# A change to a kernel

A Trainium2 kernel in raw Bass. Each change is traced through the code before it is run; then its result is given, and at the end why.

## The inputs

From the reference program:

~~~python
D_MODEL = 1024
BATCH = 1
SEQ = 128
DEPTH = 2
DEC_BATCH = 1
DEC_SEQ = 256
PAST_LEN = 128
GRID_W = 64
MIX_WIDTH = D_MODEL
GM_HEADS = 4
GM_HEAD_DIM = 64
GM_WIDTH = GM_HEADS * GM_HEAD_DIM
CHUNK = 128
HY_WIDTH = MIX_WIDTH // 4
HY_ORDER = 2
HY_SHORT = 3
HY_EMB_DIM = 33
HY_FILTER_HIDDEN = 64
HY_DECAY_TARGET = 1e-2
HY_DECAY_PCT_SHORT = 0.3
HY_DECAY_PCT_LONG = 1.5
MLA_NOPE = 64
MLA_ROPE = 32
MLA_V = 64
MLA_WIDTH = MIX_WIDTH - GM_WIDTH - HY_WIDTH
MLA_HEADS = MLA_WIDTH // MLA_V
MLA_Q_LORA = D_MODEL // 4
MLA_KV_LORA = D_MODEL // 8
ROPE_THETA = 10000.0
Q_BLOCK = 128
SPLIT_SIZES = (GM_WIDTH, GM_WIDTH, 3 * HY_WIDTH, MLA_Q_LORA, MLA_KV_LORA, MLA_ROPE)
SPLIT_POINTS = tuple(int(s) for s in np.cumsum(SPLIT_SIZES)[:-1])
IN_COLS = sum(SPLIT_SIZES)
MOE_GROUPS = 4
MOE_EXPERTS_PER_GROUP = 8
MOE_N_EXPERTS = MOE_GROUPS * MOE_EXPERTS_PER_GROUP
MOE_TOP_K = 2
MOE_D_EXPERT = 256
ALPHA = (2.0 * DEPTH) ** 0.25
BETA = (8.0 * DEPTH) ** -0.25
LN_EPS = 1e-5
~~~

The reference program's inputs, by name, type and shape:

~~~text
x_prompt: float32 [1, 128, 1024]
x_sample: float32 [1, 256, 1024]
c: float32 [1, 1024]
cache_ckv: float32 [1, 2, 128, 128]
cache_kpe: float32 [1, 2, 128, 32]
c_ctx: float32 [1024]
ln_in_g: float32 [1024]
ln_in_b: float32 [1024]
w_mod: float32 [2, 1024, 6144]
b_mod: float32 [2, 6144]
w_in: float32 [2, 1024, 1696]
gm_ln_g: float32 [2, 256]
gm_ln_b: float32 [2, 256]
gm_ws: float32 [2, 4, 128, 128]
gm_bs: float32 [2, 4, 128]
hy_conv_w: float32 [2, 3, 768]
hy_conv_b: float32 [2, 768]
hy_f_w1: float32 [2, 33, 64]
hy_f_b1: float32 [2, 64]
hy_f_w2: float32 [2, 64, 64]
hy_f_b2: float32 [2, 64]
hy_f_w3: float32 [2, 64, 1024]
hy_f_freq: float32 [2, 2, 64]
hy_bias: float32 [2, 2, 256]
mla_gq: float32 [2, 256]
mla_gkv: float32 [2, 128]
mla_wuq: float32 [2, 256, 768]
mla_wukv: float32 [2, 128, 1024]
w_out: float32 [2, 1024, 1024]
ln1_g: float32 [2, 1024]
ln1_b: float32 [2, 1024]
ln2_g: float32 [2, 1024]
ln2_b: float32 [2, 1024]
moe_w_gr: float32 [2, 1024, 4]
moe_b_gr: float32 [2, 4]
moe_w_er: float32 [2, 1024, 4, 8]
moe_b_er: float32 [2, 4, 8]
moe_w_gate: float32 [2, 32, 1024, 256]
moe_w_up: float32 [2, 32, 1024, 256]
moe_w_down: float32 [2, 32, 256, 1024]
~~~

## The kernel

This version passes the check below. Parts that the changes do not touch are left out, as marked.

~~~python
from contextlib import ExitStack
import math
import numpy as np
import concourse.bass as bass
from concourse import mybir
F32 = mybir.dt.float32
F32R = mybir.dt.float32r
I32 = mybir.dt.int32
ACT = mybir.ActivationFunctionType
ALU = mybir.AluOpType
AX = mybir.AxisListType
P = 128
D = 1024
K8 = D // P
DEPTH = 2
TT = 3
TOK = TT * P
# ... lines 18 to 20 left out
HEADS = 8
QK = 96
ROPE = 32
CH = 256
FH = 64
EMB = 33
MLA_COLS = 416
GROUPS = 4
EPG = 8
# ... lines 30 to 34 left out
MOD_CHUNKS = 6 * D // 256
MOD_GROUP = 8
MOD_GROUPS = DEPTH * MOD_CHUNKS // MOD_GROUP
IN_CHUNKS = ((0, 256), (256, 256), (512, 256), (768, 256), (1024, 256), (1280, 144), (1424, 136), (1560, 136))
OUT_CHUNKS = 4
MOE_CHUNKS = GROUPS * EPG * 3
ALPHA = (2.0 * DEPTH) ** 0.25
# ... lines 42 to 48 stand in the diff
PI_SAFE = 3.1415925
BIG = 1.0e30
C_ID, C_TRI, C_ONE, C_IOTA = 0, 128, 256, 384
# ... lines 52 to 56 left out
DFT_COLS = 2560
A_U = 4 * D
A_MLA = A_U + 2304
A_UTOK = A_MLA + TT * MLA_COLS
A_DFT = A_UTOK + TT * CH
ARENA = 2 * D + 2 * SPLIT * CHUNK
# ... lines 63 to 80 stand in the diff
    h=3, hT_raw=8, hT=8, uv=3, hy=3, mla=3,
    zc=6, gm_var=1, gm_std=1, vh=1, s_raw=2, a=1, aT_raw=2, aT=2,
    rms_ss=1, rms_var=1, rms_std=1, mla_n=1, wuq_sw=1, latT_raw=4, latT=4,
# ... lines 84 to 89 left out
def pos(kind, e, experts):
    if kind == "D":
# ... lines 92 to 95 left out
PAIR = 2 * EPG
# ... lines 97 to 99 left out
def build(nc, a, outs):
    ctx = ExitStack()
    def sb(name, shape, dt=F32):
        return ctx.enter_context(nc.sbuf_tensor(name, shape, dt))
    def sem(name):
        return ctx.enter_context(nc.semaphore(name))
    ps = [ctx.enter_context(nc.psum_tensor(f"bank{i}", [P, 512], F32)) for i in range(8)]
# ... lines 107 to 109 left out
    act_t = sb("act_t", [P, K8, TOK])
# ... lines 111 to 114 left out
    lnr = sb("lnr", [P, 2, D])
    region_k = sb("region_k", [P, 4096])
    region_k_at = nc.sbuf_base - 4 * 4096
    region_s = sb("region_s", [P, TT * D])
    region_q = sb("region_q", [P, HEADS * TOK])
    region_q_at = nc.sbuf_base - 4 * HEADS * TOK
    region_v = sb("region_v", [P, 2048])
    region_v_at = nc.sbuf_base - 4 * 2048
    region_u = arena[:, A_U:A_U + 2304]
    mla = arena[:, A_MLA:A_MLA + TT * MLA_COLS].rearrange("p (t n) -> p t n", t=TT)
    utok = arena[:, A_UTOK:A_UTOK + TT * CH].rearrange("p (t n) -> p t n", t=TT)
# ... lines 126 to 133 stand in the diff
    rows = sb("rows", [P, 932])
    cols = sb("cols", [P, 32])
    fw = sb("fw", [FH, DEPTH, 132])
    st = sb("st", [P, 128])
    xi = sb("xi", [P, 4], I32)
# ... lines 139 to 141 left out
    w_hi = nc.alloc_sbuf_tensor_at("w_hi", [P, SPLIT, CHUNK], F32R, offset=arena_at + 4 * 2 * D)
    w_lo = nc.alloc_sbuf_tensor_at("w_lo", [P, SPLIT, CHUNK], F32R, offset=arena_at + 4 * (2 * D + SPLIT * CHUNK))
    x_hi = nc.alloc_sbuf_tensor_at("x_hi", [P, 2, K8, P], F32R, offset=region_k_at)
    x_lo = nc.alloc_sbuf_tensor_at("x_lo", [P, 2, K8, P], F32R, offset=region_k_at + 4 * 2 * K8 * P)
# ... lines 146 to 151 stand in the diff
    zc = region_a[:, 0:6 * TOK].rearrange("p (c t) -> p c t", c=6)
    kT = region_k[:].rearrange("p (h t) -> p h t", h=HEADS)
    v_sb = region_v[:].rearrange("p (k n) -> p k n", k=4)
    spec = region_s[:].rearrange("p (b c n) -> p b c n", b=3, c=2)
    hy = region_q[:, 0:6 * 387].rearrange("p (c t) -> p c t", c=6)
    qT = region_q[:].rearrange("p (h t) -> p h t", h=HEADS)
# ... lines 158 to 161 left out
    yfre = region_v[:, 0:1536].rearrange("p (b c n) -> p b c n", b=3, c=2)
# ... lines 163 to 168 left out
    f_arg = region_u[0:FH, 0:384]
    f_n = region_u[0:FH, 384:768]
    hid1 = region_u[0:FH, 768:1152]
    hid2 = (region_u[0:FH, 1152:1536], ropeT[0:FH].rearrange("p c n -> p (c n)")[:, 0:TOK])
    zT = region_u[0:EMB, 1536:1920]
    rows_by_half = [r.rearrange("p (a d) -> p a d", a=3) for r in (act_t[:].rearrange("p k t -> p (k t)"), region_s[:])]
    next_lat_shift = wukv[:]
    spare = arena[:, 0:4 * D]
    cqT = spare[:, 2048:2816].rearrange("p (c t) -> p c t", c=2)
    ckvT = spare[:, 2816:3328]
    kpeb = spare[:, 3328:3712].rearrange("p (t n) -> p t n", t=4)
# ... lines 180 to 188 stand in the diff
    wslot = region_q[:, 2944:2960].rearrange("p (v n) -> p v n", n=8)
    ident = cst[:, C_ID:C_ID + P]
    tri = cst[:, C_TRI:C_TRI + P]
# ... lines 192 to 194 left out
    for name in ("x_in", "cond_in", "mlp_in", "taps_in", "cT", "mod_zero", "bmod_in", "mod_sum", "mod_out", "mod0_out",
                 "ln_var", "ln_std", "ln_scale", "normed", "pool_step", "x0", "chunk_done", "small_in", "cache_in",
# ... lines 197 to 202 left out
    e_extra = [{n: sem(f"x{l}_" + n) for n in MOE_NAMES} for l in range(DEPTH)]
    moe_full = [sem(f"moe_full{i}") for i in range(RING)]
    x_full = [[sem(f"x{l}_full{i}") for i in range(RING)] for l in range(DEPTH)]
    def at(name, l, i=None):
        return l * PER[name] + (PER[name] if i is None else i)
    mod_dram = nc.dram_tensor("mod_rows", (DEPTH, 2, 6 * D), F32, kind="Internal").ap()
# ... lines 209 to 212 left out
    def store_group(engine, g, done="mod_out"):
        engine.wait_ge(s["mod_sum"], g + 1)
        for c in range(2):
            dst = mod_rows(g // 3, c, g % 3 * 2, 2).rearrange("a b j n -> (a j) b n")
            src = mod_sums[c:P:32, g * 512:(g + 1) * 512]
            engine.dma_start(dst, src.rearrange("p (b n) -> p b n", n=64)).then_inc(s[done], 16)
    def norms(l, which, i=TT):
# ... lines 220 to 222 left out
    def fuse_rows(engine, link, three, shift_lat, tmp):
        for scale, shift in ((three[:, 1, :], three[:, 0, :]), (three[:, 2, :], shift_lat)):
            link(engine.tensor_scalar(scale, scale, 1.0, None, ALU.add))
            link(engine.tensor_tensor(tmp, scale, lnr[:, 1, :], ALU.mult))
            link(engine.tensor_tensor(shift, shift, tmp, ALU.add))
            link(engine.tensor_tensor(scale, scale, lnr[:, 0, :], ALU.mult))
    block = ctx.enter_context(nc.Block())
    @block.sync
    def _(sp):
        sp.dma_start(fw[:], a["fw"].rearrange("l p n -> p l n")).then_inc(s["mlp_in"], 16)
        sp.dma_start(zT, a["z_t"]).then_inc(s["mlp_in"], 16)
        sp.dma_start(craw[:, 0, :], a["c_ctx"].rearrange("(p k) -> p k", k=K8)).then_inc(s["cond_in"], 16)
        sp.dma_start(craw[:, 1, :], a["c"].rearrange("a (p k) -> p (a k)", k=K8)).then_inc(s["cond_in"], 16)
        def slot(n, cols, k):
            return ring[:, n % RING, 0:cols * k].rearrange("p (k n) -> p k n", k=k)
        for l in range(DEPTH):
# ... lines 239 to 242 left out
            for n in range(first, n1):
                kind, g, c = STREAM[n]
                if kind == "mod":
                    i = g * MOD_GROUP + c
                    wm = a["w_mod"][i // MOD_CHUNKS].rearrange("(p k) n -> p k n", k=K8)
                    dst, src = slot(n, 256, K8), wm[:, :, i % MOD_CHUNKS * 256:(i % MOD_CHUNKS + 1) * 256]
                elif kind == "in":
                    c0, width = IN_CHUNKS[c]
                    dst, src = slot(n, width, K8), wi[:, :, c0:c0 + width]
                else:
                    dst, src = slot(n, D, 2), wo[:, 2 * c:2 * c + 2, :]
                if n - RING >= first:
                    sp.wait_ge(s["chunk_done"], n - RING + 1)
                sp.dma_start(dst, src).then_inc(ring_full[n % RING], 16)
# ... lines 257 to 260 left out
            with sp.Fori(0, GROUPS // 2) as it:
                for i, (kind, e) in enumerate(order(PAIR)):
                    sp.wait_ge(e_main["lo"], it * (3 * PAIR) + (l * MOE_CHUNKS + i + 1))
                    sp.dma_start(ring[:, i % RING, :], expert(kind, it * PAIR + e)).then_inc(moe_full[i % RING], 16)
            sp.wait_ge(s["regs"], at("regs", l))
            extra = sp.value_load(xi[0:1, 0:1], min_val=0, max_val=EXTRA)
            def extra_loads(i):
                g = sp.value_load(xi[0:1, 1 + i:2 + i], min_val=0, max_val=GROUPS - 1)
                for j, (kind, e) in enumerate(order(EPG)):
                    if i == 0 and j < RING:
                        sp.wait_ge(e_main["lo"], (l + 1) * MOE_CHUNKS + j + 1)
                    sp.wait_ge(e_extra[l]["lo"], i * EPG * 3 + j + 1)
                    sp.dma_start(ring[:, j % RING, :], expert(kind, g * EPG + e)).then_inc(x_full[l][j % RING], 16)
            with sp.If(extra >= 1):
                extra_loads(0)
                with sp.If(extra >= 2):
                    extra_loads(1)
                    sp.wait_ge(e_extra[l]["lo"], RING + 2 * EPG * 3)
                sp.wait_ge(e_extra[l]["lo"], RING + EPG * 3)
# ... lines 280 to 282 left out
    def _(pool):
# ... lines 284 to 288 left out
        def link(ins):
            steps[0] += 1
            ins.then_inc(s["pool_step"], 1)
            pool.wait_ge(s["pool_step"], steps[0])
        def affine(t, done):
            link(pool.tensor_tensor(x[:, t, :], x[:, t, :], lnr[:, 0, :], ALU.mult))
            pool.tensor_tensor(x[:, t, :], x[:, t, :], lnr[:, 1, :], ALU.add).then_inc(s[done], 1)
        def mod_row(dst, l, c, i):
            src = mod_dram[l, c:c + 1, i * D:(i + 1) * D]
            return pool.dma_start(dst, src.to_broadcast([P, D]))
        def half_rows(l, half):
            for i, (c, what) in enumerate(((0, 0), (0, 1), (1, 1))):
                mod_row(rows_by_half[half][:, i, :], l, c, 3 * half + what).then_inc(s["mod12_in"], 16)
        for l in range(DEPTH):
# ... lines 303 to 306 left out
            def load_taps():
                pool.dma_start(w3, a["hy_f_w3"][l]).then_inc(s["taps_in"], 16)
                pool.dma_start(decay, a["decay"]).then_inc(s["taps_in"], 16)
                pool.dma_start(dft, a["dft"]).then_inc(s["taps_in"], 16)
            if l == 0:
                load_taps()
                pool.wait_ge(s["mod0_out"], 16 * MOD_OUTS)
                mod_row(next_lat_shift, l, 1, 0).then_inc(s["mod12_in"], 16)
                half_rows(l, 0)
            small = s["small_in"]
# ... lines 317 to 323 stand in the diff
                load_taps()
                for t in range(TT):
# ... lines 326 to 332 stand in the diff
            else:
                pool.wait_ge(s["x2"], at("x2", l - 1))
            row(lnr[:, 0, :], a["ln1_g"][l]).then_inc(s["ln_in"], 16)
            row(lnr[:, 1, :], a["ln1_b"][l]).then_inc(s["ln_in"], 16)
            pool.dma_start(kpeb[:, 3, 64:96], a["cache_kpe"][0, l]).then_inc(s["cache_in"], 16)
            if l == 0:
                store_group(pool, 1)
# ... lines 340 to 355 left out
            for t in range(TT):
                pool.wait_ge(s["h2"], at("h2", l, t + 1))
                affine(t, "x1")
# ... lines 359 to 364 left out
            if l + 1 < DEPTH:
                pool.wait_ge(s["lg_raw"], at("lg_raw", l))
                half_rows(l + 1, 0)
# ... lines 368 to 374 stand in the diff
            pool.dma_start(dst, x[:, t, :]).then_inc(s["y_out"], 16)
        pool.wait_ge(s["state_out"], 16 * 2 * DEPTH)
        pool.wait_ge(s["y_out"], 16 * TT)
    @block.tensor
    def _(pe):
        def filter_hidden(l, i):
# ... lines 381 to 393 stand in the diff
                              start=True, stop=True).then_inc(s["filt_raw"], 1)
        def filter_spectra(l):
# ... lines 396 to 407 stand in the diff
            n = PLACE[kind, l, c]
            pe.wait_ge(ring_full[n % RING], 16 * (n // RING + 1))
            return ring[:, n % RING, :]
# ... lines 411 to 417 stand in the diff
                        mm = pe.matmul(ps[MOD_BANK[g]][32 * j:32 * j + 32, c * 64:c * 64 + 64], cT[:, k, :],
                                       w[:, k, j * 64:j * 64 + 64], start=(k == 0), stop=(k == K8 - 1),
                                       tile_position=(0, 32 * j), skip_group_check=True)
                mm.then_inc(s["chunk_done"], 1)
# ... lines 422 to 454 stand in the diff
                    for k in range(K8):
# ... lines 456 to 468 stand in the diff
                for k in range(K8):
                    mm = pe.matmul(ps[3 + c % 4][:, 0:TOK], w[:, k, c % 2 * P:c % 2 * P + P], act_t[:, k, :],
                                   start=(k == 0), stop=(k == K8 - 1))
                if c % 2 == 1:
                    mm.then_inc(s["chunk_done"], 1)
            if l == 0:
                mod_sums_of(3)
            pe.wait_ge(s["uv"], at("uv", l))
            for c, (c0, n) in enumerate(IN_CHUNKS[5:]):
                w = loaded("in", l, 5 + c)[:, 0:n * K8].rearrange("p (k n) -> p k n", k=K8)
# ... lines 479 to 493 left out
            pe.wait_ge(s["hy"], at("hy", l))
            for c in range(2):
                for t in range(TT):
# ... lines 497 to 503 stand in the diff
                mm.then_inc(s["latT_raw"], 1)
            for t in range(4):
                mm = pe.transpose(ps[0][:, t * P:(t + 1) * P], mla[:, t, 256:384] if t < TT else cckv, ident)
            mm.then_inc(s["latT_raw"], 1)
            for t in range(4):
                mm = pe.transpose(ps[5][0:QK, t * P:(t + 1) * P], kpeb[:, t, :], ident)
            mm.then_inc(s["latT_raw"], 1)
            if l == 0:
                mod_sums_of(4, range(3, MOD_GROUP))
# ... lines 513 to 546 left out
            pe.wait_ge(s["wuq_sw"], at("wuq_sw", l))
# ... lines 548 to 560 left out
            pe.wait_ge(s["mod_sum"], MOD_GROUPS)
# ... lines 562 to 663 left out
            def run(experts, slot0, e, chunk0, v0, loop, tokens_in, g0=None):
                q0 = v0 * EPG
                ex_by, v_by = loop * PAIR, loop * 2
# ... lines 667 to 671 left out
                def gate_up(ex, kind):
                    j = ex % 2
                    if kind == "G":
                        if q0 > 0 or ex >= 2:
                            pe.wait_ge(e["hid"], ex_by + (q0 + ex - 1))
                        if ex % EPG == 0:
                            sem_in, value, by = tokens_in(ex // EPG)
# ... lines 679 to 682 left out
                    for k in range(K8):
                        for i, (xs, ws) in enumerate(((x_hi, hi), (x_hi, lo), (x_lo, hi))):
                            mm = pe.matmul(ps[j][:, cols], xs[:, sl, k, :], ws[:, k, :],
                                           start=(k == 0 and i == 0), stop=(k == K8 - 1 and i == 2))
                    mm.then_inc(e["done"], 1)
                def turn(ex):
                    pe.wait_ge(e["hid"], ex_by + (q0 + ex + 1))
                    if q0 > 0 or ex >= 1:
                        pe.wait_ge(e["hd_lo"], ex_by + (q0 + ex))
                    for k in range(2):
                        mm = pe.transpose(ps[2][:, k * P:(k + 1) * P], hd[:, ex % 2, k:FF:2], ident)
                    mm.then_inc(e["hd_raw"], 1)
                def down(ex):
                    first, last = ex % EPG == 0, ex % EPG == EPG - 1
# ... lines 697 to 703 stand in the diff
                                mm = pe.matmul(ps[4 + half][:, :], hs[:, ex % 2, k * P:(k + 1) * P],
                                               ws[:, k, half * 512:(half + 1) * 512],
                                               start=(first and k == 0 and i == 0), stop=(last and k == 1 and i == 2),
# ... lines 707 to 718 stand in the diff
                for ex in range(1, experts):
                    gate_up(ex, "G")
                    turn(ex - 1)
# ... lines 722 to 761 left out
    def _(act):
# ... lines 763 to 767 left out
        act.wait_ge(s["mod_zero"], 1)
        for l in range(DEPTH):
            bview = a["b_mod"][l].rearrange("(b j n) -> j b n", j=4, n=64)
            for c in range(2):
                act.dma_start(mod_sums[c:P:32, l * 1536:(l + 1) * 1536].rearrange("p (b n) -> p b n", n=64),
                              bview).then_inc(s["bmod_in"], 16)
# ... lines 774 to 776 left out
        def filter_hidden(l, i):
            act.wait_ge(s["sin_in"], at("sin_in", l, i + 1))
            act.activation(hid1 if i == 0 else hid2[l], f_arg, ACT.Sin).then_inc(s["hid"], 1)
        def norm(base, t):
            act.wait_ge(s["ln_var"], base + t + 1)
            act.activation(st[:, 64 + t:65 + t], st[:, 60 + t:61 + t], ACT.Sqrt).then_inc(s["ln_std"], 1)
# ... lines 783 to 807 stand in the diff
                act.activation(hy[:, c, 1:1 + P], bank[:, 0:P], ACT.Copy)
                mm = act.activation(hy[:, c, 2 + P:2 + TOK], bank[:, P:TOK], ACT.Copy)
                if c % 2 == 1:
                    mm.then_inc(s["hy"], 1)
            act.wait_ge(s["chunk_done"], last_chunk("in", l, 7))
            for t in range(TT):
                act.activation(mla[:, t, :], ps[t][:, 0:MLA_COLS], ACT.Copy).then_inc(s["mla"], 1)
# ... lines 815 to 824 left out
            for c in range(2):
                act.wait_ge(s["aT_raw"], at("aT_raw", l, c + 1))
                act.activation(act_t[:, c, :], ps[3 + c][:, 0:TOK], ACT.Copy).then_inc(s["aT"], 1)
            for c in range(2):
                act.wait_ge(s["latT_raw"], at("latT_raw", l, c + 1))
                act.activation(cqT[:, c, :], ps[(6, 2)[c]][:, 0:TOK], ACT.Copy).then_inc(s["latT"], 1)
            act.wait_ge(s["latT_raw"], at("latT_raw", l, 3))
            act.activation(ckvT, ps[0][:, :], ACT.Copy).then_inc(s["latT"], 1)
# ... lines 833 to 836 left out
            for o in range(2):
                act.wait_ge(s["ut_raw"], at("ut_raw", l, 2 * o + 1))
                act.activation(utok[:, 0:2, :].rearrange("p t n -> p (t n)"), ps[0][:, :], ACT.Copy).then_inc(s["ut"], 1)
                act.wait_ge(s["ut_raw"], at("ut_raw", l, 2 * o + 2))
                act.activation(utok[:, 2, :], ps[1][:, 0:256], ACT.Copy).then_inc(s["ut"], 1)
            for hh in range(HEADS):
# ... lines 843 to 845 left out
                act.activation(qT[0:64, hh, P:TOK], ps[b][0:64, P:TOK], ACT.Copy).then_inc(s["q_nope"], 1)
            for g in range(4):
                act.wait_ge(s["k_raw"], at("k_raw", l, g + 1))
                act.activation(kT[0:64, 2 * g, :], ps[4 + 2 * (g % 2)][0:64, :], ACT.Copy)
                act.activation(kT[0:64, 2 * g + 1, :], ps[5 + 2 * (g % 2)][0:64, :], ACT.Copy).then_inc(s["kT"], 1)
            for t in range(4):
                act.wait_ge(s["v_raw"], at("v_raw", l, t + 1))
                act.activation(v_sb[:, t, :], ps[t][:, :], ACT.Copy).then_inc(s["v"], 1)
# ... lines 854 to 886 left out
            def gathered(e, half, slot, g, loop=0):
                act.wait_ge(e["x_raw"], loop * 4 + (2 * g + half + 1))
                act.activation(x_hi[:, slot, 4 * half:4 * half + 4, :],
                               ps[3][:, :].rearrange("p (k n) -> p k n", k=4), ACT.Copy).then_inc(e["x_hi"], 1)
            def picked(e, slot, g, loop=0):
                act.wait_ge(e["picked"], loop * 2 + (g + 1))
                act.activation(selT[:, slot, :, :], ps[7][:, 0:384].rearrange("p (t n) -> p t n", t=TT), ACT.Copy)
                act.activation(wslot[:, slot, :], ps[7][:, 384:392], ACT.Copy).then_inc(e["rest"], 1)
            def run(experts, e, full, full0, chunk0, v0, loop, g0=None):
                q0 = v0 * EPG
                ex_by, v_by, c_by = loop * PAIR, loop * 2, loop * (3 * PAIR)
                def high(c):
                    act.wait_ge(full[c % RING], loop * (16 * 3 * PAIR // RING) + 16 * (full0 + c // RING + 1))
                    act.wait_ge(e["done"], c_by + (chunk0 + c + 1))
                    act.activation(w_hi[:, c % SPLIT, :], ring[:, c % RING, :], ACT.Copy).then_inc(e["hi"], 1)
                for c in range(SPLIT):
                    high(c)
                for c, (kind, ex) in enumerate(order(experts)):
                    if kind == "G" and ex > 0 or (kind, ex) == ("D", experts - 1):
                        turned = ex - 1 if kind == "G" else ex
                        act.wait_ge(e["hd_raw"], ex_by + (q0 + turned + 1))
                        act.activation(hd_hi[:, turned % 2, :], ps[2][:, 0:FF], ACT.Copy).then_inc(e["hd_hi"], 1)
                    if kind == "U":
                        act.wait_ge(e["done"], c_by + (SPLIT + chunk0 + c + 1))
                        if q0 > 0 or ex >= 2:
                            act.wait_ge(e["hid"], ex_by + (q0 + ex - 1))
# ... lines 913 to 918 left out
                                picked(e, 1 - nth, g0 + 1 + nth, loop)
                    if kind == "D" and ex % EPG == EPG - 1:
                        act.wait_ge(e["done"], c_by + (SPLIT + chunk0 + c + 1))
# ... lines 922 to 928 stand in the diff
            g0 = l * GATHERS
            for half in range(2):
                gathered(e_main, half, 0, g0)
            picked(e_main, 0, g0)
            act.wait_ge(s["mod0_out"], 16 * MOD_OUTS)
# ... lines 934 to 951 left out
    def _(dve):
        steps = [0]
        def link(ins):
            steps[0] += 1
            ins.then_inc(s["dve_step"], 1)
            dve.wait_ge(s["dve_step"], steps[0])
        def norm_stats(t):
            xt, lnst = x[:, t, :], st[:, 80 + 14 * t:94 + 14 * t]
            dve.bn_stats(lnst[:, 0:6], xt[:, 0:512])
            link(dve.bn_stats(lnst[:, 6:12], xt[:, 512:1024]))
            link(dve.bn_aggr(lnst[:, 12:14], lnst[:, 0:12]))
            dve.tensor_scalar(st[:, 60 + t:61 + t], lnst[:, 13:14], LN_EPS, None, ALU.add).then_inc(s["ln_var"], 1)
        def norm_scale(base, t):
            dve.wait_ge(s["ln_std"], base + t + 1)
            rstd = st[:, 124 + t:125 + t]
            link(dve.reciprocal(rstd, st[:, 64 + t:65 + t]))
            dve.tensor_scalar(st[:, 76 + t:77 + t], st[:, 92 + 14 * t:93 + 14 * t], -1.0, rstd, ALU.mult, ALU.mult)\
                .then_inc(s["ln_scale"], 1)
        def affine(base, t, done):
            dve.wait_ge(s["normed"], base + t + 1)
            link(dve.tensor_tensor(x[:, t, :], x[:, t, :], lnr[:, 0, :], ALU.mult))
            dve.tensor_tensor(x[:, t, :], x[:, t, :], lnr[:, 1, :], ALU.add).then_inc(s[done], 1)
        def modulated(half, t, done, base=None):
# ... lines 975 to 985 left out
        dve.memset(mod_sums, 0.0).then_inc(s["mod_zero"], 1)
# ... lines 987 to 992 left out
        def filter_hidden(l, i):
            if i == 0:
                dve.wait_ge(s["filt_in"], at("filt_in", l))
                if l > 0:
# ... lines 997 to 1003 stand in the diff
            link(dve.scalar_tensor_tensor(f_arg, f_n, -TWO_PI_HI, f_arg, ALU.mult, ALU.add))
            link(dve.scalar_tensor_tensor(f_arg, f_n, -TWO_PI_LO, f_arg, ALU.mult, ALU.add))
            dve.tensor_scalar(f_arg, f_arg, PI_SAFE, -PI_SAFE, ALU.min, ALU.max).then_inc(s["sin_in"], 1)
        def filter_taps(l):
            dve.wait_ge(s["taps_in"], 48 * (l + 1))
            for t in range(TT):
                for o in range(2):
                    dve.wait_ge(s["filt_raw"], at("filt_raw", l, 2 * t + o + 1))
                    raw = ps[2 * t + o]
                    dve.tensor_tensor(f_tmp[:, 0:CH], raw[:, 0:CH], decay[:, t, :], ALU.mult)
                    link(dve.scalar_tensor_tensor(f_tmp[:, CH:2 * CH], raw[:, CH:2 * CH], cst[:, C_MASK + t:C_MASK + t + 1],
                                                  decay[:, t, :], ALU.mult, ALU.mult))
                    dve.tensor_tensor(f_sum[:, t, o * CH:(o + 1) * CH], f_tmp[:, 0:CH], f_tmp[:, CH:2 * CH], ALU.add)
                    last = dve.tensor_tensor(f_dif[:, t, o * CH:(o + 1) * CH], f_tmp[:, 0:CH], f_tmp[:, CH:2 * CH],
                                             ALU.subtract)
                    if o == 0:
                        link(last)
# ... lines 1021 to 1053 stand in the diff
                dve.wait_ge(s["mod12_in"], 64)
# ... lines 1055 to 1065 stand in the diff
            sq4 = utok.rearrange("p t (h d) -> p t h d", h=4)
            def per_head(c):
                return st[:, c:c + 12].rearrange("p (t h) -> p t h", t=TT)
# ... lines 1069 to 1071 left out
            link(dve.tensor_tensor(vh4, v4, per_head(0).unsqueeze(3).to_broadcast([P, TT, 4, GW]), ALU.subtract))
# ... lines 1073 to 1101 left out
            dve.tensor_tensor(kpeb[:, 1:3, 64:96], kpeb[:, 1:3, 64:96], turn, ALU.add).then_inc(s["mla_n"], 1)
            for hh in range(4):
# ... lines 1104 to 1107 left out
                last = dve.scalar_tensor_tensor(u, mixed, bs_c[:, hh:hh + 1], u, ALU.add, ALU.mult)
            last.then_inc(s["a"], 1)
            dve.wait_ge(s["hT_raw"], at("hT_raw", l))
            for c in range(6):
                dve.wait_ge(s["hy"], at("hy", l, c // 2 + 1))
                for o, i, n in ((0, 0, P), (P, P + 1, LAT)):
                    link(dve.tensor_scalar(zc[:, c, o:o + n], hy[:, c, i + 1:i + 1 + n], cw[:, 1, c:c + 1],
                                           cw[:, 3, c:c + 1], ALU.mult, ALU.add))
                    link(dve.scalar_tensor_tensor(zc[:, c, o:o + n], hy[:, c, i:i + n], cw[:, 0, c:c + 1],
                                                  zc[:, c, o:o + n], ALU.mult, ALU.add))
                    last = dve.scalar_tensor_tensor(zc[:, c, o:o + n], hy[:, c, i + 2:i + 2 + n], cw[:, 2, c:c + 1],
                                                    zc[:, c, o:o + n], ALU.mult, ALU.add)
                last.then_inc(s["zc"], 1)
# ... lines 1121 to 1126 stand in the diff
                    uc, us = ps[2 + b][:, 0:CH], ps[2 + b][:, CH:2 * CH]
                    hc, hs = spec[:, b, 0, o * CH:(o + 1) * CH], spec[:, b, 1, o * CH:(o + 1) * CH]
                    for part, (f, g, op) in enumerate(((hc, hs, ALU.subtract), (hs, hc, ALU.add))):
                        dve.tensor_tensor(ytmp[:, 0:CH], uc, f, ALU.mult)
                        link(dve.tensor_tensor(ytmp[:, CH:2 * CH], us, g, ALU.mult))
                        last = dve.tensor_tensor(yfre[:, b, part, :], ytmp[:, 0:CH], ytmp[:, CH:2 * CH], op)
                        if part == 0:
                            link(last)
                    last.then_inc(s["yf"], 1)
# ... lines 1136 to 1154 left out
            for hh in range(HEADS):
# ... lines 1156 to 1163 left out
                for i, (o, n) in enumerate(((0, 384), (384, P), (512, 384))):
                    last = dve.tensor_scalar(probs[:, o:o + n], probs[:, o:o + n], st[:, 42 + i:43 + i], None, ALU.mult)
                last.then_inc(s["pn"], 1)
# ... lines 1167 to 1172 left out
            for t in range(TT):
# ... lines 1174 to 1177 left out
                for half in range(2):
                    cols = slice(half * 512, (half + 1) * 512)
                    last = dve.tensor_tensor(h[:, t, cols], ps[2 * t + half][:, :], gates[:, min(t, 1), cols], ALU.mult)
# ... lines 1181 to 1204 left out
            for t in range(TT):
                last = dve.tensor_tensor(prod[:, t], logits[:, t, 4:36].rearrange("p (g e) -> p g e", g=4),
# ... lines 1207 to 1214 left out
            dve.tensor_tensor(rt[:, 292:295], rt[:, 416:419], rt[:, 340:343], ALU.subtract).then_inc(s["lg_sh"], 1)
# ... lines 1216 to 1253 left out
            def pick(v, e, loop=0):
                for t in range(TT):
                    who = tgt[:, t, bass.ds(loop * 2 + v, 1)]
                    last = dve.tensor_scalar(sel[:, t, :], iota, who, None, ALU.is_equal)
                last.then_inc(e["sel"], 1)
# ... lines 1259 to 1264 left out
            def run(experts, slot0, e, chunk0, v0, loop, rest_in, g0=None):
                q0 = v0 * EPG
                ex_by, v_by, c_by = loop * PAIR, loop * 2, loop * (3 * PAIR)
                def low(c):
                    dve.wait_ge(e["hi"], c_by + (chunk0 + c + 1))
                    dve.tensor_tensor(w_lo[:, c % SPLIT, :], ring[:, c % RING, :], w_hi[:, c % SPLIT, :].bitcast(F32),
                                      ALU.subtract).then_inc(e["lo"], 1)
                def summed(visit, t):
                    dve.wait_ge(e["sct"], v_by * TT + (TT * (v0 + visit) + t + 1))
                    for half in range(2):
                        dst = moe[:, t, half * 512:(half + 1) * 512]
                        last = dve.tensor_tensor(dst, dst, ps[6 + half][:, :], ALU.add)
                    last.then_inc(e["acc"], 1)
                for c in range(SPLIT):
                    low(c)
                for c, (kind, ex) in enumerate(order(experts)):
                    if kind == "G" and ex > 0 or (kind, ex) == ("D", experts - 1):
                        turned = ex - 1 if kind == "G" else ex
                        dve.wait_ge(e["hd_hi"], ex_by + (q0 + turned + 1))
                        dve.tensor_tensor(hd_lo[:, turned % 2, :], ps[2][:, 0:FF],
                                          hd_hi[:, turned % 2, :].bitcast(F32), ALU.subtract).then_inc(e["hd_lo"], 1)
                    if kind == "U":
                        if ex % EPG == 0:
                            sem_in, value, by = rest_in(ex // EPG)
# ... lines 1289 to 1293 left out
                        dve.scalar_tensor_tensor(hd[:, ex % 2, :], ps[ex % 2][:, FF:2 * FF],
                                                 wslot[:, sl, ex % EPG:ex % EPG + 1], sg[:, ex % 2, :],
                                                 ALU.mult, ALU.mult).then_inc(e["hid"], 1)
                        if experts == PAIR:
# ... lines 1298 to 1300 left out
                            if ex in SCATTER:
                                summed(0, SCATTER[ex])
                            if ex in (1, 8):
# ... lines 1304 to 1309 stand in the diff
                    summed(experts // EPG - 1, t)
            g0 = l * GATHERS
            pick(0, e_main)
# ... lines 1313 to 1315 left out
            with dve.Fori(0, GROUPS // 2) as it:
                run(PAIR, 0, e_main, l * MOE_CHUNKS, l * GROUPS, it, lambda visit: (e_main["rest"], g0 + visit + 1, 2), g0)
# ... lines 1318 to 1353 left out
def packed(w):
# ... lines 1355 to 1364 left out
    return dict(
        rows=np.concatenate([flat(n) for n in ("gm_ln_g", "gm_ln_b", "mla_gq", "mla_gkv", "moe_b_gr", "moe_b_er")], 1),
        cols=np.concatenate(columns, 2),
        fw=np.concatenate([w1, np.asarray(w["hy_f_w2"]), np.asarray(w["hy_f_b1"])[:, :, None],
# ... lines 1369 to 1372 left out
def tables():
# ... lines 1374 to 1395 left out
    dft = np.zeros((P, DFT_COLS))
# ... lines 1397 to 1430 left out
~~~

## The check

Each version is built for the chip and then run in the instruction-level simulator with its race detector on. The run must end, and the outputs must be finite and agree with the reference within bounds. A version can fail by a data race, a semaphore race, a deadlock, NaN or inf, wrong values, a read of memory that it has not written, or a refusal by the build. The simulator fills memory that was never written with NaN and refuses most reads of bytes that still belong to an earlier tile. The race detector takes semaphore waits and drains, with what follows from them, as order. Queue order serves between TensorE's matmuls and transposes, except in the row-tile case below; on another engine it does not order a compute instruction's write after an earlier compute instruction's read, whatever the distance. It also counts as data races, when nothing orders them, two engines on one PSUM bank and 32-partition quadrant, reads included; two matmuls from different row tiles of one tiling mode into one bank and quadrant; and two Pool instructions in which different Q7 cores both read or both write the same 16 partitions, the cores being counted from each operand's start partition. A wait on an engine's compute instruction covers its earlier compute instructions. Most reads of SBUF or PSUM bytes last written under another tensor's name are refused, padding included.

## Change 1, to the kernel above

~~~diff
--- before.py
+++ after.py
@@ -42,7 +42,7 @@
 LN_EPS = 1e-5
 RMS_EPS = 1e-6
 QK_SCALE = 1.0 / math.sqrt(QK)
-SMALL_LOADS = 6
+SMALL_LOADS = 4
 MAGIC = 1.5 * 2.0 ** 23
 TWO_PI_HI = 6.28125
 TWO_PI_LO = 2.0 * math.pi - 6.28125
@@ -63,18 +63,19 @@
 A_CT = A_DFT + DFT_COLS
 assert A_CT + 34 * K8 <= ARENA - MOD_GROUPS * 512
 def stream():
-    def mod(*groups):
-        return [("mod", g, i) for g in groups for i in range(MOD_GROUP)]
+    def mod(*groups, chunks=range(MOD_GROUP)):
+        return [("mod", g, i) for g in groups for i in chunks]
     def w_in(l, *chunks):
         return [("in", l, c) for c in chunks]
     out = [[("out", l, c) for c in range(OUT_CHUNKS)] for l in range(DEPTH)]
-    return (mod(0, 1) + w_in(0, 0, 1) + mod(2) + w_in(0, 2, 3, 4) + mod(3) + w_in(0, 5, 6, 7) + mod(4, 5) + out[0]
+    return (mod(0) + mod(1, chunks=range(4)) + w_in(0, 0, 1) + mod(1, chunks=range(4, MOD_GROUP)) + mod(2)
+            + w_in(0, 2, 3, 4) + mod(3) + w_in(0, 5, 6, 7) + mod(4, 5) + out[0]
             + w_in(1, *range(len(IN_CHUNKS))) + out[1])
 STREAM = stream()
 PLACE = {chunk: n for n, chunk in enumerate(STREAM)}
-SPEC_BANKS = ((6, 7), (4, 5), (6, 7))
-HT_BANKS = (6, 7, 6, 7, 0, 6, 1, 7)
-MOD_BANK = (7, 6, 7, 7, 7, 7)
+SPEC_BANKS = (((0, 1), (2, 3), (4, 5)), ((6, 7), (4, 5), (6, 7)))
+HT_BANKS = ((6, 0, 1, 2, 3, 4, 5, 6), (6, 7, 6, 7, 0, 6, 1, 7))
+MOD_BANK = (6, 7, 7, 7, 7, 7)
 MOD_OUTS = 2
 PER = dict(
     filt_in=1, hid_in=1, sin_in=2, hid=2, filt_raw=6, filt_eo=3, spec_raw=3, spec=3,
@@ -126,8 +127,10 @@
     dft = arena[:, A_DFT:A_DFT + DFT_COLS]
     cst = sb("cst", [P, C_END])
     ropeT = sb("ropeT", [QK, 2, LAT])
-    wuq = sb("wuq", [P, 2, HEADS * QK])
-    wuq_sw = sb("wuq_sw", [P, 2, HEADS * ROPE])
+    region_w = sb("region_w", [P, 2048])
+    region_w_at = nc.sbuf_base - 4 * 2048
+    wuq = region_w[:, 0:2 * HEADS * QK].rearrange("p (c n) -> p c n", c=2)
+    wuq_sw = region_w[:, 2 * HEADS * QK:2048].rearrange("p (c n) -> p c n", c=2)
     wukv = sb("wukv", [P, HEADS * 128])
     wsT = sb("wsT", [P, 4, P])
     wr = sb("wr", [P, K8, 36])
@@ -146,6 +149,9 @@
     hd_hi = nc.alloc_sbuf_tensor_at("hd_hi", [P, 2, FF], F32R, offset=region_v_at + 4 * 768)
     hd_lo = nc.alloc_sbuf_tensor_at("hd_lo", [P, 2, FF], F32R, offset=region_q_at + 4 * 2432)
     mod_sums = arena[:, ARENA - MOD_GROUPS * 512:ARENA]
+    y_hi = nc.alloc_sbuf_tensor_at("y_hi", [P, D], F32R, offset=region_q_at + 4 * 384)
+    y_lo = nc.alloc_sbuf_tensor_at("y_lo", [P, D], F32R, offset=region_w_at + 4 * D)
+    selT = nc.alloc_sbuf_tensor_at("selT", [P, 2, TT, P], F32R, offset=region_v_at)
     cT = arena[:, A_CT:A_CT + 32 * K8].rearrange("p (k n) -> p k n", k=K8)
     craw = arena[:, A_CT + 32 * K8:A_CT + 34 * K8].rearrange("p (c k) -> p c k", c=2)
     h = region_a[:].rearrange("p (t d) -> p t d", t=TT)
@@ -180,9 +186,7 @@
     cckv = spare[:, 3712:3840]
     qtmp = spare[:, 3840:4096]
     moe = region_s[:].rearrange("p (t d) -> p t d", t=TT)
-    selT = region_v[:, 0:768].rearrange("p (v t n) -> p v t n", v=2, t=TT)
     sel = region_q[:, 0:384].rearrange("p (t n) -> p t n", t=TT)
-    y_sb = region_q[:, 384:1408]
     sg = region_q[:, 1408:1920].rearrange("p (b n) -> p b n", b=2)
     hd = region_q[:, 1920:2432].rearrange("p (b n) -> p b n", b=2)
     rt = region_v[:, 1536:2048]
@@ -317,7 +321,6 @@
             row(rows[:], a["rows"][l]).then_inc(small, 16)
             pool.dma_start(cols[:], a["cols"][l]).then_inc(small, 16)
             pool.dma_start(wsT[:].rearrange("p h q -> p (h q)"), a["gm_ws_t"][l]).then_inc(small, 16)
-            pool.dma_start(wuq[:], a["mla_wuq"][l].rearrange("(c p) n -> p c n", p=P)).then_inc(small, 16)
             pool.dma_start(wr[:].rearrange("p k n -> p (k n)"), a["w_router"][l]).then_inc(small, 16)
             if l > 0:
                 pool.wait_ge(s["ln_var"], norms(l - 1, 2, 1))
@@ -326,7 +329,8 @@
                     pool.wait_ge(s["h"], at("h", l, t + 1))
                     affine(t, "x2")
             pool.wait_ge(s["h"], at("h", l))
-            pool.dma_start(wukv[:], a["mla_wukv"][l]).then_inc(small, 16)
+            pool.dma_start(wuq, a["mla_wuq"][l].rearrange("(c p) n -> p c n", p=P)).then_inc(s["cache_in"], 16)
+            pool.dma_start(wukv[:], a["mla_wukv"][l]).then_inc(s["cache_in"], 16)
             pool.dma_start(cckv, a["cache_ckv"][0, l]).then_inc(s["cache_in"], 16)
             if l == 0:
                 pool.wait_ge(s["x0"], TT)
@@ -368,7 +372,7 @@
                 mod_row(next_lat_shift, l + 1, 1, 0).then_inc(s["mod12_in"], 16)
                 pool.wait_ge(s["mod12_in"], 64 * (2 * l + 3))
                 pool.wait_ge(s["ln_in"], 32 * (2 * l + 3))
-                fuse_rows(pool, link, rows_by_half[0], next_lat_shift, wuq[:].rearrange("p c n -> p (c n)")[:, 0:D])
+                fuse_rows(pool, link, rows_by_half[0], next_lat_shift, region_w[:, 0:D])
         for t in range(TT):
             pool.wait_ge(s["x2"], at("x2", DEPTH - 1, t + 1))
             dst = outs[0][0] if t == 0 else outs[1][0, (t - 1) * P:t * P]
@@ -381,13 +385,13 @@
             if i == 0:
                 if l > 0:
                     pe.wait_ge(s["sin_in"], at("sin_in", l - 1))
-                pe.matmul(ps[0][0:FH, 0:TOK], fw[0:EMB, l, 0:64], zT, start=True, stop=True).then_inc(s["filt_in"], 1)
+                pe.matmul(ps[7][0:FH, 0:TOK], fw[0:EMB, l, 0:64], zT, start=True, stop=True).then_inc(s["filt_in"], 1)
             else:
                 pe.wait_ge(s["hid"], at("hid", l, 1))
-                pe.matmul(ps[1][0:FH, 0:TOK], fw[:, l, 64:128], hid1, start=True, stop=True).then_inc(s["hid_in"], 1)
+                pe.matmul(ps[7][0:FH, 0:TOK], fw[:, l, 64:128], hid1, start=True, stop=True).then_inc(s["hid_in"], 1)
         def filter_taps(l):
             pe.wait_ge(s["taps_in"], 48 * (l + 1))
-            pe.wait_ge(s["hid"], at("hid", DEPTH - 1))
+            pe.wait_ge(s["hid"], at("hid", l))
             for t in range(TT):
                 for o in range(2):
                     pe.matmul(ps[2 * t + o][:, :], hid2[l][:, t * P:(t + 1) * P], w3[:, o * 512:(o + 1) * 512],
@@ -396,12 +400,12 @@
             pe.wait_ge(s["filt_eo"], at("filt_eo", l))
             for b in range(3):
                 tiles = (0,) if b == 0 else (1, 2)
-                if b == 2:
+                if b == 2 and l > 0:
                     pe.wait_ge(s["spec"], at("spec", l, 1))
                 for part, (m_ctx, m_lat, src) in enumerate(((G_C, F_C, f_sum), (G_S, F_S, f_dif))):
                     for i, t in enumerate(tiles):
                         o = m_ctx if b == 0 else m_lat + i * 256 + (b - 1) * P
-                        mm = pe.matmul(ps[SPEC_BANKS[b][part]][:, :], dft[:, o:o + P], src[:, t, :],
+                        mm = pe.matmul(ps[SPEC_BANKS[l][b][part]][:, :], dft[:, o:o + P], src[:, t, :],
                                        start=(i == 0), stop=(i == len(tiles) - 1))
                 mm.then_inc(s["spec_raw"], 1)
         def loaded(kind, l, c):
@@ -411,7 +415,7 @@
         def mod_sums_of(g, chunks=range(MOD_GROUP)):
             for c in chunks:
                 if c == 0 and g >= 2:
-                    pe.wait_ge(s["mod_sum"], 1 if g == 2 else g)
+                    pe.wait_ge(s["mod_sum"], g)
                 w = loaded("mod", g, c).rearrange("p (k n) -> p k n", k=K8)
                 for k in range(K8):
                     for j in range(4):
@@ -422,33 +426,38 @@
         pe.wait_ge(s["mlp_in"], 32)
         filter_hidden(0, 0)
         pe.wait_ge(s["cT"], 2)
-        mod_sums_of(0, range(2))
+        mod_sums_of(0, range(3))
         filter_hidden(0, 1)
-        mod_sums_of(0, range(2, 4))
+        mod_sums_of(0, range(3, 6))
         filter_hidden(1, 0)
-        mod_sums_of(0, range(4, 6))
+        mod_sums_of(0, range(6, MOD_GROUP))
         filter_hidden(1, 1)
-        mod_sums_of(0, range(6, MOD_GROUP))
         filter_taps(0)
-        mod_sums_of(1)
+        pe.wait_ge(s["sin_in"], at("sin_in", 1))
+        mod_sums_of(1, range(2))
+        filter_spectra(0)
+        mod_sums_of(1, range(2, 4))
         pe.wait_ge(s["x_in"], 16 * (TT + 2))
         for l in range(DEPTH):
             if l > 0:
                 filter_taps(l)
             pe.wait_ge(s["h"], at("h", l))
             if l == 0:
-                pe.wait_ge(s["mod_sum"], 2)
+                pe.wait_ge(s["mod_sum"], 1)
+                pe.wait_ge(s["spec"], at("spec", l))
+            banks = HT_BANKS[l]
             for k in range(K8):
-                if HT_BANKS[k] in HT_BANKS[:k]:
-                    earlier = max(i for i in range(k) if HT_BANKS[i] == HT_BANKS[k])
+                if banks[k] in banks[:k]:
+                    earlier = max(i for i in range(k) if banks[i] == banks[k])
                     pe.wait_ge(s["hT"], at("hT", l, earlier + 1))
-                if k == 4:
+                if l > 0 and k == 4:
                     pe.wait_ge(s["filt_eo"], at("filt_eo", l, 1))
                 for t in range(TT):
-                    mm = pe.transpose(ps[HT_BANKS[k]][:, t * P:(t + 1) * P], h[:, t, k:D:K8], ident)
+                    mm = pe.transpose(ps[banks[k]][:, t * P:(t + 1) * P], h[:, t, k:D:K8], ident)
                 mm.then_inc(s["hT_raw"], 1)
             pe.wait_ge(s["hT"], at("hT", l))
-            pe.wait_ge(s["filt_eo"], at("filt_eo", l, 2))
+            if l > 0:
+                pe.wait_ge(s["filt_eo"], at("filt_eo", l, 2))
             for c in range(2):
                 w = loaded("in", l, c).rearrange("p (k n) -> p k n", k=K8)
                 for t in range(TT):
@@ -456,13 +465,14 @@
                         mm = pe.matmul(ps[t][:, c * 256:(c + 1) * 256], act_t[:, k, t * P:(t + 1) * P], w[:, k, :],
                                        start=(k == 0), stop=(k == K8 - 1))
                 mm.then_inc(s["chunk_done"], 1)
-            filter_spectra(l)
             if l == 0:
-                pe.wait_ge(s["spec"], at("spec", l))
+                mod_sums_of(1, range(4, MOD_GROUP))
                 mod_sums_of(2)
+            else:
+                filter_spectra(l)
             for c in range(6):
                 w = loaded("in", l, 2 + c // 2).rearrange("p (k n) -> p k n", k=K8)
-                if 1 <= c <= 3:
+                if l > 0 and 1 <= c <= 3:
                     pe.wait_ge(s["spec"], at("spec", l, (0, 2, 2, 3)[c]))
                 if c == 4:
                     pe.wait_ge(s["hy"], at("hy", l, 1))
@@ -497,7 +507,7 @@
                     mm = pe.transpose(ps[3 + c][:, t * P:(t + 1) * P], uv[:, t, c * P:(c + 1) * P], ident)
                 mm.then_inc(s["aT_raw"], 1)
             pe.wait_ge(s["mla_n"], at("mla_n", l))
-            pe.wait_ge(s["cache_in"], 32 * (l + 1))
+            pe.wait_ge(s["cache_in"], 64 * (l + 1))
             for c in range(2):
                 for t in range(TT):
                     mm = pe.transpose(ps[(6, 2)[c]][:, t * P:(t + 1) * P], mla[:, t, c * P:(c + 1) * P], ident)
@@ -697,7 +707,7 @@
                     hi, lo = weights("D", ex)
                     pe.wait_ge(e["hd_lo"], ex_by + (q0 + ex + 1))
                     if first and v0 + ex > 0:
-                        pe.wait_ge(e["y"], v_by * 2 + 2 * (v0 + ex // EPG))
+                        pe.wait_ge(e["y"], v_by * 4 + 4 * (v0 + ex // EPG))
                     for k in range(2):
                         for i, (hs, ws) in enumerate(((hd_hi, hi), (hd_hi, lo), (hd_lo, hi))):
                             for half in range(2):
@@ -707,12 +717,14 @@
                                                skip_group_check=True)
                     mm.then_inc(e["done"], 1)
                 def scatter(visit, t):
-                    pe.wait_ge(e["y"], v_by * 2 + 2 * (v0 + visit + 1))
+                    pe.wait_ge(e["y"], v_by * 4 + 4 * (v0 + visit + 1))
                     if v0 + visit > 0 or t > 0:
                         pe.wait_ge(e["acc"], v_by * TT + (TT * (v0 + visit) + t))
-                    for half in range(2):
-                        mm = pe.matmul(ps[6 + half][:, :], selT[:, (slot0 + visit) % 2, t, :],
-                                       y_sb[:, half * 512:(half + 1) * 512], start=True, stop=True)
+                    for i, y in enumerate((y_hi, y_lo)):
+                        for half in range(2):
+                            mm = pe.matmul(ps[6 + half][:, :], selT[:, (slot0 + visit) % 2, t, :],
+                                           y[:, half * 512:(half + 1) * 512], start=(i == 0), stop=(i == 1),
+                                           skip_group_check=True)
                     mm.then_inc(e["sct"], 1)
                 gate_up(0, "G")
                 gate_up(0, "U")
@@ -783,25 +795,29 @@
             act.wait_ge(s["ln_scale"], base + t + 1)
             act.activation(x[:, t, :], x[:, t, :], ACT.Identity, scale=st[:, 124 + t:125 + t],
                            bias=st[:, 76 + t:77 + t]).then_inc(s["normed"], 1)
+        def spectra(l):
+            for b in range(3):
+                act.wait_ge(s["spec_raw"], at("spec_raw", l, b + 1))
+                act.activation(spec[:, b, 0, :], ps[SPEC_BANKS[l][b][0]][:, :], ACT.Copy)
+                act.activation(spec[:, b, 1, :], ps[SPEC_BANKS[l][b][1]][:, :], ACT.Copy).then_inc(s["spec"], 1)
         filter_hidden(0, 0)
         norm(0, 0)
         filter_hidden(0, 1)
         norm(0, 1)
         filter_hidden(1, 0)
+        store_group(act, 0, "mod0_out")
+        filter_hidden(1, 1)
         norm(0, 2)
-        filter_hidden(1, 1)
-        store_group(act, 0, "mod0_out")
+        spectra(0)
         for l in range(DEPTH):
             for k in range(K8):
                 act.wait_ge(s["hT_raw"], at("hT_raw", l, k + 1))
-                act.activation(act_t[:, k, :], ps[HT_BANKS[k]][:, 0:TOK], ACT.Copy).then_inc(s["hT"], 1)
+                act.activation(act_t[:, k, :], ps[HT_BANKS[l][k]][:, 0:TOK], ACT.Copy).then_inc(s["hT"], 1)
             act.wait_ge(s["chunk_done"], last_chunk("in", l, 1))
             for t in range(TT):
                 act.activation(uv[:, t, :], ps[t][:, :], ACT.Gelu_apprx_tanh).then_inc(s["uv"], 1)
-            for b in range(3):
-                act.wait_ge(s["spec_raw"], at("spec_raw", l, b + 1))
-                act.activation(spec[:, b, 0, :], ps[SPEC_BANKS[b][0]][:, :], ACT.Copy)
-                act.activation(spec[:, b, 1, :], ps[SPEC_BANKS[b][1]][:, :], ACT.Copy).then_inc(s["spec"], 1)
+            if l > 0:
+                spectra(l)
             for c in range(6):
                 act.wait_ge(s["chunk_done"], last_chunk("in", l, 2 + c // 2))
                 bank = ps[3 + c % 4]
@@ -922,7 +938,7 @@
                         if v0 + ex // EPG > 0:
                             act.wait_ge(e["sct"], v_by * TT + TT * (v0 + ex // EPG))
                         for half in range(2):
-                            act.activation(y_sb[:, half * 512:(half + 1) * 512], ps[4 + half][:, :], ACT.Copy)\
+                            act.activation(y_hi[:, half * 512:(half + 1) * 512], ps[4 + half][:, :], ACT.Copy)\
                                 .then_inc(e["y"], 1)
                     if c + SPLIT < 3 * experts:
                         high(c + SPLIT)
@@ -997,7 +1013,7 @@
                     dve.wait_ge(s["hid"], at("hid", l - 1))
             else:
                 dve.wait_ge(s["hid_in"], at("hid_in", l))
-            link(dve.tensor_scalar(f_arg, ps[i][0:FH, 0:TOK], fw[:, l, 128 + i:129 + i], fw[:, l, 130 + i:131 + i],
+            link(dve.tensor_scalar(f_arg, ps[7][0:FH, 0:TOK], fw[:, l, 128 + i:129 + i], fw[:, l, 130 + i:131 + i],
                                    ALU.add, ALU.mult))
             link(dve.tensor_scalar(f_n, f_arg, 0.5 / math.pi, MAGIC, ALU.mult, ALU.add))
             link(dve.tensor_scalar(f_n, f_n, MAGIC, None, ALU.subtract))
@@ -1021,33 +1037,36 @@
                     else:
                         last.then_inc(s["filt_eo"], 1)
                         dve.wait_ge(s["filt_eo"], at("filt_eo", l, t + 1))
-            dve.wait_ge(s["small_in"], 16 * SMALL_LOADS * (l + 1))
+        def swap_queries(l):
+            dve.wait_ge(s["cache_in"], 64 * (l + 1))
             for c in range(2):
                 pe_cols = wuq[:, c, :].rearrange("p (h n) -> p h n", n=QK)
                 sw = wuq_sw[:, c, :].rearrange("p (h n) -> p h n", n=ROPE)
                 dve.tensor_copy(sw[:, :, 0:ROPE:2], pe_cols[:, :, 65:QK:2])
                 last = dve.tensor_copy(sw[:, :, 1:ROPE:2], pe_cols[:, :, 64:QK:2])
             last.then_inc(s["wuq_sw"], 1)
-            for col in (0, 1 + P, 2 + TOK):
-                link(dve.memset(hy[:, :, col:col + 1], 0.0))
         dve.wait_ge(s["mlp_in"], 32)
         filter_hidden(0, 0)
         dve.wait_ge(s["x_in"], 16 * (TT + 2))
         dve.wait_ge(s["ln_in"], 32)
-        for t in range(TT):
-            norm_stats(t)
-            norm_scale(0, t)
-            if t + 1 < TT:
-                filter_hidden((t + 1) // 2, (t + 1) % 2)
-            affine(0, t, "x0")
-        filter_hidden(1, 1)
-        dve.wait_ge(s["bmod_in"], 16 * 2 * DEPTH)
-        dve.wait_ge(s["mod_zero"], 1)
         def add_group(g):
             dve.wait_ge(s["chunk_done"], last_chunk("mod", g, MOD_GROUP - 1))
             sums = mod_sums[:, g * 512:(g + 1) * 512]
             dve.tensor_tensor(sums, sums, ps[MOD_BANK[g]][:, :], ALU.add).then_inc(s["mod_sum"], 1)
+        def input_norm(t):
+            norm_stats(t)
+            norm_scale(0, t)
+            affine(0, t, "x0")
+        input_norm(0)
+        filter_hidden(0, 1)
+        input_norm(1)
+        filter_hidden(1, 0)
+        dve.wait_ge(s["bmod_in"], 16 * 2 * DEPTH)
+        dve.wait_ge(s["mod_zero"], 1)
         add_group(0)
+        filter_hidden(1, 1)
+        input_norm(2)
+        filter_taps(0)
         for l in range(DEPTH):
             if l == 0:
                 dve.wait_ge(s["x0"], TT)
@@ -1055,11 +1074,14 @@
                 for t in range(TT):
                     modulated(0, t, "h")
             dve.wait_ge(s["h"], at("h", l))
+            if l > 0:
+                filter_taps(l)
+            dve.wait_ge(s["small_in"], 16 * SMALL_LOADS * (l + 1))
+            for col in (0, 1 + P, 2 + TOK):
+                link(dve.memset(hy[:, :, col:col + 1], 0.0))
+            link(dve.memset(kpeb[:, :, 0:64], 0.0))
             if l == 0:
                 add_group(1)
-            filter_taps(l)
-            link(dve.memset(kpeb[:, :, 0:64], 0.0))
-            if l == 0:
                 add_group(2)
             v4 = uv[:, :, CH:2 * CH].rearrange("p t (h d) -> p t h d", h=4)
             vh4 = vh.rearrange("p t (h d) -> p t h d", h=4)
@@ -1121,6 +1143,7 @@
             dve.wait_ge(s["zc"], at("zc", l))
             if l == 0:
                 add_group(4)
+            swap_queries(l)
             for o in range(2):
                 for b in range(3):
                     dve.wait_ge(s["uf_raw"], at("uf_raw", l, 3 * o + b + 1))
@@ -1304,6 +1327,12 @@
                                 nth = ex // 8
                                 dve.wait_ge(e["picked"], loop * 2 + (g0 + 1 + nth))
                                 pick(1 + nth, e, loop)
+                    if kind == "D" and ex % EPG == EPG - 1:
+                        for half in range(2):
+                            dve.wait_ge(e["y"], v_by * 4 + (4 * (v0 + ex // EPG) + half + 1))
+                            part = slice(half * 512, (half + 1) * 512)
+                            dve.tensor_tensor(y_lo[:, part], ps[4 + half][:, :], y_hi[:, part].bitcast(F32),
+                                              ALU.subtract).then_inc(e["y"], 1)
                     if c + SPLIT < 3 * experts:
                         low(c + SPLIT)
                 for t in range(TT):
~~~

### Trace

1. Hunks in diff order.
 - `SMALL_LOADS` goes from 6 to 4.
 - `stream()` splits mod group 1 around in-chunks 0 and 1. `SPEC_BANKS`, `HT_BANKS` and `MOD_BANK` change, the first two becoming per layer.
 - `region_w` (2048 columns) holds `wuq` and `wuq_sw`.
 - `y_hi` sits in region_q columns 384..1407, `y_lo` in region_w columns 1024..2047, and `selT` becomes F32R in region_v columns 0..767. `y_sb` goes.
 - Pool: the `wuq` and `wukv` loads now count in `cache_in`. `fuse_rows` uses `region_w[:, 0:D]`.
 - PE: the filter MLP moves to bank 7. Layer 0's taps and spectra run before the loop. The hT and spec waits change, `cache_in` is 64 per layer, `y` is 4 per visit, and scatter does four matmuls.
 - ACT: `spectra(l)` is factored out, the prologue is reordered, and `y_hi` is written.
 - DVE: the prologue is reordered, `swap_queries` is moved, and new `y_lo` subtractions also increment `e["y"]`.

2. Counts of loads. The printed small loads are rows, cols, wsT and wr, which is 4. The old 6 were these plus `wuq` and `wukv`. `cache_in` now gets wuq, wukv, cckv and kpeb: 4*16 = 64 per layer. PE and DVE both wait `64 * (l + 1)`, the full total each time, so no partial count is trusted. Layer 1's loads come after pool's wait on `h` at layer 1.

3. Stream against PE order. PE takes mod0 in chunks 0-2, 3-5 and 6-7, then mod1 0-1 and 2-3, in 0 and 1, mod1 4-7, and mod2. The stream lists mod0, mod1 0-3, in 0,1, mod1 4-7, mod2. They match, so ring slot and `chunk_done` order agree.

4. Does bank 7 conflict in the prologue?
 - `filter_hidden(0,1)` waits `hid` 1, which follows `sin_in` 1 and so DVE's read of bank 7.
 - `filter_hidden(1,0)` waits `sin_in` 2, and `(1,1)` waits `hid` 3.
 - mod group 1, also in bank 7, is behind `pe.wait_ge(s["sin_in"], at("sin_in", 1))`, which is 4.
 - Group 2 reuses bank 7 after `mod_sum` 2, which is `add_group(1)`.
 Each reuse has its own wait.

5. Can the prologue deadlock?
 - DVE: fh00, norm 0, fh01, norm 1, fh10, add_group(0), fh11, norm 2, taps.
 - ACT: fh00, norm 0, fh01, norm 1, fh10, store_group (mod_sum 1), fh11, norm 2, spectra.
 - PE: fh00, mod0 part, fh01, part, fh10, rest of mod0, fh11, taps, spectra.
 DVE's `add_group(0)` needs the last mod0 chunk, which PE issues before fh11. No engine waits on something behind its own wait.

6. Layer 0 spectra and hT. `filter_spectra(0)` writes banks 0-5 after `filt_eo` 3, when DVE has read all taps. The hT transposes use 6,0,1,2,3,4,5,6 after `mod_sum` 1 (bank 6 read) and `spec` 3 (banks 0-5 read). For k=7 the earlier index is 0, so it waits `hT` 1. The in-projection follows `hT` 8, which covers banks 0-6. Where `f_sum`, `f_dif` and `f_tmp` lie is left out, so their overlap with early readers cannot be judged.

7. Aliases.
 - `y_lo` covers wuq columns 1024..1535 and all of `wuq_sw`. Both are written afresh per layer, by the DMA and by `swap_queries`, before PE reads them.
 - `fuse_rows` uses region_w columns 0..1023, disjoint from `y_lo` during the MoE.
 - `selT` ends at column 768, where `hd_hi` begins. `y_hi` ends at 1408, where `sg` begins, and starts where `sel` ends.
 - Both scatter operands are F32R. The four matmuls put start on i=0 and stop on i=1 in each of banks 6 and 7, one open group per bank.

8. `swap_queries(l)` now sits after `zc` on DVE. Its `cache_in` wait is met by loads issued before the transposes. PE waits `wuq_sw` before the query matmuls. The new place delays the copy without removing its gate.

9. The new shared counter `e["y"]`. ACT, per visit:
 `act.activation(y_hi[...], ps[4 + half][:, :], ACT.Copy).then_inc(e["y"], 1)` for half 0 and 1.
 DVE, per visit:
 `dve.wait_ge(e["y"], v_by * 4 + (4 * (v0 + ex // EPG) + half + 1))`, then a subtract that reads `ps[4 + half]` and `y_hi[:, part]` and does `.then_inc(e["y"], 1)`.
 First visit, base 0: ACT half 0 gives y=1. DVE's wait for 1 passes and it issues subtract 0. DVE's next wait is y >= 2. Which increments can supply the second count? ACT half 1 can, and so can DVE's own subtract 0. Nothing orders those two: subtract 0 depends only on ACT half 0.

10. Following the second supplier: y=1 from ACT half 0, +1 from DVE subtract 0, total 2. Subtract 1 may then start with ACT half 1 unfinished. It reads `y_hi[:, 512:1024]` while ACT writes it, and both engines read bank 5. Even when ACT half 1 happens to finish first, the wait at 2 does not identify it. By the Trainium skill's ScalarE and VectorE cost figures, half 1 takes about 0.43 µs more at 0.833 ns per element, and a PSUM-source subtract of 512 fp32 takes about 0.66 µs. The usual run would therefore reach 2 through ACT, with right values, while the ambiguity stays.

11. Later trips. On the main loop's second visit (base 4) the waits are 5 and 6, and ACT half 0 plus DVE subtract 0 again reach 6. The same holds at base 8 on iteration 1, since `v_by * 4` is 8. Is the base itself safe? PE waits for all 4 before scattering, and ACT waits on `sct` before the next visit's `y_hi` writes, so each visit starts from a full count. The fault is inside each visit, at half 1 only.

12. PE's own waits, `4 * (v0 + visit + 1)` in scatter and `4 * (v0 + ex // EPG)` in `down`, ask for the full total. All four increments must have arrived, so these waits are sound. Only the intermediate threshold is unsound.

13. Weighing. The prologue, banks, load counts and aliases close as far as printed. The DVE wait on `e["y"]` for half 1 can be met by ACT's second copy or by DVE's first subtract, two unordered increments, on every visit. The unordered access to bank 5 and to the second half of `y_hi` follows from that and is the second-ranked form. The forecast is a semaphore race reported at the first MoE visit of layer 0, with a data race the nearest alternative.

Verdict before the run: it fails with a semaphore race (chance of passing: 5 in 100).

### Result

The version failed with a semaphore race.

~~~text
SemaphoreRace: DVE (I-12624) waits for semaphore $207 e_y >= 2, which can be met by Activation (I-10200) (incremented it to 2) and also by DVE (I-12620) (incremented it to 3): on hardware the wait may pass after either.
~~~

## Trying a fix

Step 9 found it. DVE I-12624 is subtract 1's wait for `e_y` >= 2; Activation I-10200, the half 1 copy, brings 2, and DVE I-12620, subtract 0, brings 3. One wait for both copies before either subtract separates these two increments.

~~~diff
--- before.py
+++ after.py
@@ -1329,6 +1329,6 @@
                                 pick(1 + nth, e, loop)
                     if kind == "D" and ex % EPG == EPG - 1:
+                        dve.wait_ge(e["y"], v_by * 4 + (4 * (v0 + ex // EPG) + 2))
                         for half in range(2):
-                            dve.wait_ge(e["y"], v_by * 4 + (4 * (v0 + ex // EPG) + half + 1))
                             part = slice(half * 512, (half + 1) * 512)
                             dve.tensor_tensor(y_lo[:, part], ps[4 + half][:, :], y_hi[:, part].bitcast(F32),
~~~

At base + 2 only the two ACT copies can fill the count, because both subtracts now increment after the wait. The total stays four, so PE's waits hold, and the next visit's copies follow PE's full wait. ACT needs neither subtract to finish its copies, so no deadlock is added. The remaining risk is a fault in layer 1 or in left-out lines that this report hid. Chance of passing: 84 in 100.

The patched version passed the check.

The run confirms that the detector accepts the one wait at base + 2, and that no fault hidden behind the first one shows, layer 1 included; the patched version was not run on a chip. The patch cures the fault and keeps the whole split into `y_hi` and `y_lo`. It gives up the overlap of subtract 0 with ACT's second copy. A separate semaphore for DVE's increments, if one were free, would keep that overlap.

## Why change 1 failed

Where each increment is 1, as here, a wait for at least a count identifies its suppliers only if every other increment is ordered after the wait, or after the increments that it counted. The message states the rule as "the wait may pass after either". Before the change only ACT incremented `e["y"]`, in its own order, and DVE did not wait on it, so no threshold was ambiguous.

A chip is exposed too. If the wait passes on DVE's increment, DVE may read an unfinished half of `y_hi`, and both engines may read bank 5, which the Trainium skill's PSUM page counts as a `PSUM_COLLISION`, reads against reads included. Timing probably favours ACT, but no semaphore guarantees it.

The trace in hindsight. Steps 9 and 10 decided it, and step 10 also expected ACT to reach 2 first, as the message shows.

One number in step 10 is wrong: "half 1 takes about 0.43 µs more". That is only the per-element part, 512 × 0.833 ns. With the ScalarE page's 186 ns fixed cost less 93 ns overlap it is about 0.52 µs, still under the subtract's 0.66 µs, so the conclusion stands.

Step 11 says that "ACT waits on `sct` before the next visit's `y_hi` writes". The line stands under `if v0 + ex // EPG > 0:`, and `v0` is 0 in layer 0, so in that layer the first visit of the second loop trip has no such wait. There the wait on `e["done"]` gives the order, likely because PE issues the earlier scatters before that matmul; the lines that end its run are left out.

Step 6 left the place of `f_sum`, `f_dif` and `f_tmp` open. The patched version keeps those parts of the change and passes, so the check does not object to them. The data race ranked second was a consequence of the same fault, and the patched version does not have it.

To carry over. When a second engine starts incrementing a semaphore, recount every threshold: where each increment is 1, as here, each increment that a wait does not count must be ordered after the wait, or after the increments that it counts. Here the waiting engine's own earlier increment could stand in for the other engine's later one.
